# A change to a kernel

A Trainium2 kernel in raw Bass. Each change is traced through the code before it is run; then its result is given, and at the end why.

## The inputs

From the reference program:

~~~python
D_MODEL = 1024
BATCH = 1
SEQ = 1024
DEPTH = 2
GRID_W = 64
CTX_LEN = 256
RET_HEADS = 8
RET_DK = 64
RET_DV = 64
QK_WIDTH = RET_HEADS * RET_DK
RET_WIDTH = RET_HEADS * RET_DV
CONV_CH = 512
CONV_WIDTH = 31
MIX_WIDTH = RET_WIDTH + CONV_CH
D_FF = 4 * D_MODEL
CHUNK = 128
ROPE_BASE = 10000.0
LN_EPS = 1e-5
DEEPNORM_ALPHA = (2 * DEPTH) ** 0.25
DEEPNORM_BETA = (8 * DEPTH) ** -0.25
Q_OFF = 0
K_OFF = Q_OFF + QK_WIDTH
V_OFF = K_OFF + QK_WIDTH
G_OFF = V_OFF + RET_WIDTH
A_OFF = G_OFF + RET_WIDTH
B_OFF = A_OFF + CONV_CH
IN_WIDTH = B_OFF + CONV_CH
kernel_name = 'hybrid_retention_conformer_dit'
_drawn_inputs = setup_inputs
def setup_inputs(seed: int = 0) -> dict:
    key = jax.random.key(seed)
    ks = jax.random.split(key, 22)
    f32 = jnp.float32
    def nrm(k, shape, s):
        return jax.random.normal(k, shape, f32) * s
    base_rate = jnp.log(-jnp.log1p(-(2.0 ** (-5.0 - jnp.arange(RET_HEADS, dtype=f32)))))
    v_scale = jnp.ones((IN_WIDTH,), f32).at[V_OFF:G_OFF].set(DEEPNORM_BETA)
    return {
        'x': nrm(ks[0], (BATCH, SEQ, D_MODEL), 1.0),
        'c': nrm(ks[1], (BATCH, D_MODEL), 1.0),
        'ctx': nrm(ks[2], (BATCH, CTX_LEN, D_MODEL), 1.0),
        'c_ctx': nrm(ks[3], (D_MODEL,), 1.0),
        'w_ada': nrm(ks[4], (DEPTH, D_MODEL, 6 * D_MODEL), 0.5 * D_MODEL ** -0.5),
        'b_ada': nrm(ks[5], (DEPTH, 6 * D_MODEL), 0.01),
        'w_in': nrm(ks[6], (DEPTH, D_MODEL, IN_WIDTH), D_MODEL ** -0.5) * v_scale,
        'ret_log_rate_fwd': base_rate + nrm(ks[7], (DEPTH, RET_HEADS), 0.1),
        'ret_log_rate_bwd': base_rate + nrm(ks[8], (DEPTH, RET_HEADS), 0.1),
        'ret_gn_w': 1.0 + nrm(ks[9], (DEPTH, RET_WIDTH), 0.02),
        'ret_gn_b': nrm(ks[10], (DEPTH, RET_WIDTH), 0.02),
        'conv_w': nrm(ks[11], (DEPTH, CONV_WIDTH, CONV_CH), CONV_WIDTH ** -0.5),
        'conv_b': nrm(ks[12], (DEPTH, CONV_CH), 0.02),
        'conv_ln_w': 1.0 + nrm(ks[13], (DEPTH, CONV_CH), 0.02),
        'conv_ln_b': nrm(ks[14], (DEPTH, CONV_CH), 0.02),
        'w_out': nrm(ks[15], (DEPTH, MIX_WIDTH, D_MODEL), DEEPNORM_BETA * MIX_WIDTH ** -0.5),
        'ln1_w': 1.0 + nrm(ks[16], (DEPTH, D_MODEL), 0.02),
        'ln1_b': nrm(ks[17], (DEPTH, D_MODEL), 0.02),
        'w_ff1': nrm(ks[18], (DEPTH, D_MODEL, D_FF), D_MODEL ** -0.5),
        'w_ff2': nrm(ks[19], (DEPTH, D_FF, D_MODEL), DEEPNORM_BETA * D_FF ** -0.5),
        'ln2_w': 1.0 + nrm(ks[20], (DEPTH, D_MODEL), 0.02),
        'ln2_b': nrm(ks[21], (DEPTH, D_MODEL), 0.02),
    }
def setup_inputs(seed=0):
    import zlib
    import numpy as np
    out = dict(_drawn_inputs(seed))
    spreads = {}
    factors = {'b_ada': 6.312,
     'ret_log_rate_fwd': 22.648,
     'ret_log_rate_bwd': 22.712,
     'ret_gn_w': 41.925,
     'ret_gn_b': 41.938,
     'conv_b': 8.0,
     'conv_ln_w': 34.129,
     'conv_ln_b': 34.402}
    for name, (base, spread) in spreads.items():
        noise = np.random.default_rng([zlib.crc32(name.encode()), seed]).standard_normal(out[name].shape)
        drawn = base * np.exp(spread * noise) if base else spread * noise
        out[name] = jnp.asarray(drawn.astype(out[name].dtype))
    for name, factor in factors.items():
        out[name] = (out[name] * factor).astype(out[name].dtype)
    return out
~~~

## The kernel

This version passes the check below. Parts that the changes do not touch are left out, as marked.

~~~python
from contextlib import ExitStack
import numpy as np
import concourse.bass as bass
from concourse import mybir
from concourse.alu_op_type import AluOpType as ALU
F32 = mybir.dt.float32
F32R = mybir.dt.float32r
ACT = mybir.ActivationFunctionType
AX = mybir.AxisListType
P = 128
D = 1024
KT = D // P
DEPTH = 2
CTX_TILES, LAT_TILES = 2, 8
NT = CTX_TILES + LAT_TILES
NTOK = NT * P
HEADS, DK = 8, 64
PAIRS = HEADS // 2
# ... lines 19 to 24 left out
EPS = 1e-5
# ... lines 26 to 31 left out
IN_UNITS, OUT_UNITS = 24, 8
# ... lines 33 to 40 left out
UNIT_OF = {group: sum(2 if kind == "AB" else 4 for kind, _ in GROUPS[:i]) for i, group in enumerate(GROUPS)}
# ... lines 42 to 48 left out
def mix_in_plan(layer):
# ... lines 50 to 60 left out
        return max(n for n, st in enumerate(steps) if st[:2] == (kind, group[1]))
# ... lines 62 to 68 left out
    rows = []
    while n < len(steps) or posts or len(valued) < PAIRS * len(tiles) or ada or rows:
# ... lines 71 to 87 left out
        else:
# ... lines 89 to 97 left out
            if ada and not evacs:
                plan.append(("ada", *ada[0]))
                g, half = ada.pop(0)
# ... lines 101 to 139 left out
def shape_constants():
# ... lines 141 to 143 left out
    cols = np.stack([-(i + 1), -(P - i), -(P - 1 - i), -i], axis=1)
# ... lines 145 to 149 left out
    one = np.ones((CTX_TILES * P, DK // 2), f)
    rope = np.stack([np.concatenate([one, cos]), np.concatenate([0 * one, sin])], axis=1)
    rope = rope.reshape(NT, P, 2, DK // 2).transpose(1, 0, 2, 3)
    const = np.concatenate([np.eye(P, dtype=f), -np.maximum(dist, 0), -np.maximum(-dist, 0), cols], axis=1)
    return {"const_cols": np.ascontiguousarray(const, dtype=f),
            "const_rope": np.ascontiguousarray(rope, dtype=f)}
def layer_counts(l):
    n = len(tiles_of(l))
    runs = len(chunks_of(l))
    conv_steps, q_tiles, ret_steps = 4 * runs, PAIRS * NT, PAIRS * n
    t_in, t_mlp = (1 + runs if l else runs) * KT, runs * KT
    hidden, shares = 2 * runs * NBLK, 2 * n * NBLK
# ... lines 162 to 175 stand in the diff
        rot_part=4 * q_tiles, rot_done=2 * q_tiles,
# ... lines 177 to 183 stand in the diff
    for name in "y_done y_read y_add".split():
        counts[name] = shares
    pairs = {"g_st": 8 * ret_steps, "o_st": 8 * ret_steps}
    pairs.update({name: 8 * n for name in "o_in g_in cv_in res_in".split()})
    return counts, pairs
def build(nc, x, c, ctx, c_ctx, w_ada, b_ada, w_in, rate_f, rate_b, gn_w, gn_b, conv_w, conv_b,
          cln_w, cln_b, w_out, ln1_w, ln1_b, w_ff1, w_ff2, ln2_w, ln2_b, const_cols, const_rope, out):
    es = ExitStack()
    with es:
        es.enter_context(nc.allow_non_contiguous_dma(reason="small per-channel columns"))
        def sb(name, shape, dt=F32):
            return es.enter_context(nc.sbuf_tensor(name, shape, dt))
        def sem(name):
            return es.enter_context(nc.semaphore(name))
        ada_d = nc.dram_tensor("ada_rows", (DEPTH, 2, 6 * D), F32, kind="Internal").ap()
        o_d = nc.dram_tensor("retention_rows", (DEPTH, NTOK, 512), F32, kind="Internal").ap()
# ... lines 200 to 205 left out
        x_hi, x_lo = x_hl[:, 0], x_hl[:, 1]
# ... lines 207 to 211 left out
        KEEP, Y_SIZE = 656, 6400
        WORK = KEEP + NT * D + Y_SIZE
        work = sb("work", [P, WORK])
# ... lines 215 to 227 left out
        keep = carver(0, KEEP)
        ident = keep(P)
        expo = keep(4)
        neg_half = keep(16)
        decay = keep(2, HEADS)
        q_dec = keep(HEADS, 2)
        k_dec = keep(HEADS, 2)
        k_dec_raw = keep(HEADS, 2)
        c_dec = keep(2, PAIRS)
        cw = keep(4, TAPS)
        cb = keep(4)
        modc = keep(4, 2, KT)
        bn = keep(2, 12)
        mv = keep(2, 2)
        rs = keep(2, 1)
# ... lines 243 to 249 stand in the diff
        m = carver(XA, WORK)
        v_sb = m(NT, P)
        qk_t = m(NT, 2, P)
        kv_u = m(NT, 2, DK)
        state = m(NT, 2, DK)
        u_t = m(2, UT)
        acc = m(NTOK)
        rope = m(NT, 2, DK // 2)
        masks = m(HEADS, P)
# ... lines 259 to 268 left out
        o_out = m(2, P)
        sig = m(512)
        dist = inter.rearrange("p (a b) -> p a b", b=P)
# ... lines 272 to 278 stand in the diff
        sq = y(512)
        z_t = y(512)
        ln1_rows = work[:, YA:YA + 2 * D].rearrange("p (a b) -> p a b", b=D)
        y = carver(YA, WORK)
        gate2 = y(2, D)
# ... lines 284 to 286 left out
        ln2_rows = work[:, YA + 2 * D:YA + 4 * D].rearrange("p (a b) -> p a b", b=D)
# ... lines 288 to 290 left out
        banks = [es.enter_context(nc.psum_tensor(f"bank{i}", [P, 512], F32)) for i in range(8)]
        ps_proj = banks[0:PROJ_BANKS]
# ... lines 293 to 302 left out
        dve_chain, out_st = sem("dve_chain"), sem("out_st")
        x_st = sem("x_st")
        counts, pairs = layer_counts(0)
        S = {name: sem(name) for name in counts}
# ... lines 307 to 314 left out
        BEFORE = [counted_before(l) for l in range(DEPTH)]
# ... lines 316 to 344 left out
        def fetch(act, parity, parts):
            for cols, src in parts:
                dst = raw[:, parity, cols]
                if len(src.shape) == 3:
                    dst = dst.rearrange("p (a b) -> p a b", b=src.shape[2])
# ... lines 350 to 358 left out
        def unit_released(eng, l, u):
            s0 = BEFORE[l]
            if u < IN_UNITS:
                kind, i = group = group_of_unit(u)
                part = u - UNIT_OF[group]
# ... lines 364 to 368 left out
            else:
                g, part = (u - IN_UNITS) // 4, u % 4
# ... lines 371 to 405 left out
        def project(pe, l, u0, t, out_ps, first_tile, last_tile, done, part=slice(0, 512)):
            cols = slice(t * P, (t + 1) * P)
# ... lines 408 to 431 left out
        def beside_ln1(l):
            T, k, turns = tiles_of(l), 0, []
# ... lines 434 to 464 left out
                eng.wait_ge(S["ln1_done"], BEFORE[l]["ln1_done"] + tiles_of(l).index(t_last) + 1)
# ... lines 466 to 477 left out
        def row_of(l, p, t):
            T = tiles_of(l)
            return p * len(T) + T.index(t)
        block = es.enter_context(nc.Block())
        @block.sync
        def _(sp):
# ... lines 484 to 491 left out
            def ada_stored(groups):
                for par in range(2):
                    sp.wait_ge(ada_st[par], 16 * (groups // 2))
            def modulation(l, which, done):
                for i, sec in enumerate((0, 1, 3, 4)[2 * which:2 * which + 2]):
                    for cd in range(2):
                        sp.dma_start(modc[:, 2 * which + i, cd, :], ada_d[l, cd, sec * D:(sec + 1) * D].rearrange("(k p) -> p k", p=P)).then_inc(done, 16)
            def small_loads(l):
                for d, rate in enumerate((rate_f, rate_b)):
# ... lines 501 to 506 stand in the diff
                if g >= ADA_BUFS:
                    sp.wait_ge(ada_row, g - ADA_BUFS + 1)
                ada_load(sp, g)
                ada_bias_load(sp, g)
                if g == ADA_BUFS:
                    sp.dma_start(X[:, 0:CTX_TILES, :], ctx.rearrange("a (t p) d -> p (a t) d", p=P)).then_inc(S["x_in"], 16)
                    sp.dma_start(X[:, CTX_TILES:, :], x.rearrange("a (t p) d -> p (a t) d", p=P)).then_inc(S["x_in"], 16)
# ... lines 514 to 518 left out
            for l in range(DEPTH):
                s0, T = BEFORE[l], tiles_of(l)
                n = len(T)
                if l == 0:
                    small_loads(l)
                else:
                    for i, (t0, nt) in enumerate(chunks_of(DEPTH - 1)):
                        ln_source_ready(sp, l, 0, t0 + nt - 1)
                        rows_at = slice((t0 - CTX_TILES) * P, (t0 - CTX_TILES + nt) * P)
                        sp.dma_start(x_d[rows_at, :].rearrange("(t p) d -> p t d", p=P), X[:, t0:t0 + nt, :]).then_inc(x_st, 16)
                sp.wait_ge(S["split_in"], s0["split_in"] + N_IN0)
                if l:
# ... lines 531 to 536 stand in the diff
                for a in plan:
                    if a[0] == "evac" and steps[a[1]][0] == "Q":
                        _, p, t = steps[a[1]]
                        if has_query(l, t):
                            sp.wait_ge(S["evac_q"], s0["evac_q"] + queries_before(l, q) + 1)
                            sp.dma_start(g_d[l, t * P:(t + 1) * P, p * P:(p + 1) * P], g_out[:, q % 2, :]).then_inc(S["g_st"][q % 2], 16)
                        q += 1
# ... lines 544 to 551 stand in the diff
                            sp.wait_ge(S["conv_op"], s0["conv_op"] + (ct + 1) * TAPS * R)
                            c0 = conv_ranges(l)[0][0]
# ... lines 554 to 559 stand in the diff
                    sp.wait_ge(S["g_st"][par], s0["g_st"] + 16 * (n * PAIRS // 2))
                    sp.wait_ge(S["o_st"][par], s0["o_st"] + 16 * (n * PAIRS // 2))
                sp.wait_ge(S["cv_st"], s0["cv_st"] + 64)
                def residual(j):
                    t = T[j]
                    sp.wait_ge(S["mixtr_done"], s0["mixtr_done"] + j + 1)
# ... lines 566 to 569 left out
                    elif t < CTX_TILES:
# ... lines 571 to 573 left out
                    sp.dma_start(X[:, t, :], src).then_inc(S["res_in"][j % 2], 16)
                for j in range(n):
                    t = T[j]
                    if j >= 2:
                        sp.wait_ge(S["mix_a"], s0["mix_a"] + j - 1)
                        sp.wait_ge(S["cvt_done"], s0["cvt_done"] + j - 1)
                    sp.dma_start(X[:, t, 0:512], o_d[l, t * P:(t + 1) * P, :]).then_inc(S["o_in"][j % 2], 16)
                    sp.dma_start(g_in[:, j % 2, :], g_d[l, t * P:(t + 1) * P, :]).then_inc(S["g_in"][j % 2], 16)
                    sp.dma_start(cv_in[:, j % 2, :, :], cv_d[l, :, :, t * P:(t + 1) * P].rearrange("c p n -> p c n")).then_inc(S["cv_in"][j % 2], 16)
                    if j == 3:
                        for g in range(ada_all - ADA_LATE, ada_all):
# ... lines 585 to 591 stand in the diff
                        modulation(l, 1, S["mod2_in"])
                    if j >= 2:
                        residual(j - 2)
                residual(n - 2)
# ... lines 596 to 601 stand in the diff
                for cd in range(2):
                    sp.dma_start(gate2[:, cd, :], ada_d[l, cd, 5 * D:6 * D].partition_broadcast(P)).then_inc(S["gate2_in"], 16)
                sp.wait_ge(S["h_split"], s0["h_split"] + 2 * len(chunks_of(l)) * NBLK)
                for i, r in enumerate((ln2_w, ln2_b)):
                    sp.dma_start(ln2_rows[:, i, :], r[l].partition_broadcast(P)).then_inc(S["gate2_in"], 16)
                if l + 1 < DEPTH:
                    small_loads(l + 1)
                if l == DEPTH - 1:
                    for j, t in enumerate(T):
                        sp.wait_ge(S["ln2_done"], s0["ln2_done"] + j + 1)
                        sp.dma_start(out[0, (t - CTX_TILES) * P:(t - CTX_TILES + 1) * P, :], X[:, t, :]).then_inc(out_st, 16)
            sp.wait_ge(out_st, 16 * LAT_TILES)
        @block.tensor
        def _(pe):
# ... lines 616 to 631 left out
            for l in range(DEPTH):
                s0, T = BEFORE[l], tiles_of(l)
# ... lines 634 to 636 left out
                def project_step(i):
# ... lines 638 to 645 left out
                    s, cols = slot_of(u), slice(t0 * P, (t0 + nt) * P)
# ... lines 647 to 667 left out
                for a in plan:
# ... lines 669 to 699 left out
                        nc.tensor.matmul(ps_sc[:, 0:2 * P], qk_t[:, t, 1, :], q_diag[:, r % 2, :], start=True, stop=True).then_inc(S["score_done"], 1)
# ... lines 701 to 709 left out
                        nc.tensor.matmul(ps_o[:, P:3 * P], qk_t[:, t, 0, :], s_diag[:, r % 2, :], start=True, stop=True).then_inc(S["val_done"], 1)
                    elif a[0] == "ada":
                        _, g, half = a
# ... lines 713 to 717 left out
                for st in range(n + 3):
                    if st < n:
# ... lines 720 to 722 left out
                        elif st == 0:
                            pe.wait_ge(S["post_evac"], s0["post_evac"] + n * PAIRS)
                            pe.wait_ge(S["u_evac"], s0["u_evac"] + NT * PAIRS)
                            pe.wait_ge(S["prob_done"], s0["prob_done"] + n * PAIRS)
                            pe.wait_ge(S["comb_b"], s0["comb_b"] + n * PAIRS)
# ... lines 728 to 730 left out
                        mm.then_inc(S["cvt_done"], 1)
                        if st < ADA_LATE:
                            for half in range(2):
                                ada_products(pe, ADA_FIRST + ADA_TAIL * (l + 1) - ADA_LATE + st, half)
                    j = st - 3
                    if j >= 0:
                        pe.wait_ge(S["mix_lo"], s0["mix_lo"] + j + 1)
                        if j >= 2:
                            pe.wait_ge(S["z_read"], s0["z_read"] + j - 1)
                        project(pe, l, IN_UNITS, T[j], ps_z[j % 2][:, :], j == 0, j == n - 1, S["z_done"])
# ... lines 741 to 747 stand in the diff
                            pe.wait_ge(ada_row, ADA_FIRST + ADA_TAIL * (l + 1) - ADA_LATE)
                        for k in range(KT):
                            mm = nc.tensor.transpose(ps_m[k // 4][:, (k % 4) * P:(k % 4 + 1) * P], X[:, T[j], k * P:(k + 1) * P], ident)
                        mm.then_inc(S["mixtr_done"], 1)
                for j, steps_now in enumerate(beside_ln1(l)):
                    if j < n:
                        pe.wait_ge(S["z_read"], s0["z_read"] + n + j - 1)
                        project(pe, l, IN_UNITS + 4, T[j], ps_z[j % 2][:, :], j == 0, j == n - 1, S["z_done"])
# ... lines 756 to 760 left out
                def hidden(b, ci, first):
                    t0, nt = chunks[ci]
                    for f in range(2):
# ... lines 764 to 768 left out
                        cols = slice(t0 * P, (t0 + nt) * P)
# ... lines 770 to 778 left out
                def share(b, first):
                    for ti, t in enumerate(T):
                        for half in range(2):
# ... lines 782 to 789 left out
                            for f in range(2):
                                wc = slice(half * 512, (half + 1) * 512)
                                cols = slice(t * P, (t + 1) * P)
# ... lines 793 to 806 left out
        def _(act):
# ... lines 808 to 816 left out
            def modulate_step(l, which, j):
# ... lines 818 to 823 left out
                nc.scalar.activation(mod32[:, j % 2, 0:n * P], tr_bank(which, j)[:, 0:n * P], ACT.Identity,
                                     bias=modc[:, 2 * which, cd, k:k + 1], scale=modc[:, 2 * which + 1, cd, k:k + 1]).then_inc(S["mod_in"], 1)
            for l in range(DEPTH):
                s0, T = BEFORE[l], tiles_of(l)
# ... lines 828 to 840 left out
                for a in plan:
                    if a[0] == "load":
                        load(l, a[1])
                    elif a[0] == "masks":
# ... lines 845 to 852 left out
                        for h in range(2):
                            rows64 = slice(h * DK, (h + 1) * DK)
                            last = nc.scalar.activation(c_dec[rows64, :, :], decay[rows64, :, h::2], ACT.Exp, scale=-float(P))
# ... lines 856 to 897 left out
                    elif a[0] == "post":
# ... lines 899 to 906 left out
                        for h in range(2):
                            r64 = slice(h * DK, (h + 1) * DK)
                            last = nc.scalar.activation(kv_u[r64, t, :, :], ps_u[r64, h * P:(h + 1) * P].rearrange("p (a b) -> p a b", b=DK), ACT.Copy)
                        last.then_inc(S["u_evac"], 1)
                    elif a[0] == "scores":
                        _, p, t = a
                        r = row_of(l, p, t)
                        if r >= 2:
                            act.wait_ge(S["score_done"], s0["score_done"] + r - 1)
                        act.wait_ge(S["post_evac"], s0["post_evac"] + r + 1)
                        for h in range(2):
                            r64 = slice(h * DK, (h + 1) * DK)
                            last = nc.scalar.activation(q_diag[r64, r % 2, h * P:(h + 1) * P], qk_t[r64, t, 0, :], ACT.Copy)
                        last.then_inc(S["qd_done"], 1)
                    elif a[0] == "values":
                        _, p, t = a
                        r = row_of(l, p, t)
                        act.wait_ge(S["scan_op"], s0["scan_op"] + 2 * NT * (p + 1))
                        if r >= 2:
                            act.wait_ge(S["val_done"], s0["val_done"] + r - 1)
                        for h in range(2):
# ... lines 928 to 954 stand in the diff
                load(l, IN_UNITS + 7)
                load(l, IN_UNITS + OUT_UNITS)
                load(l, IN_UNITS + OUT_UNITS + 1)
                act.wait_ge(S["one_added"], s0["one_added"] + 2)
                for turn, steps_now in enumerate(beside_ln1(l)):
# ... lines 960 to 1010 left out
        def _(pool):
            nc.gpsimd.memset(neg_half, -0.5).then_inc(half_set, 1)
            pool.wait_ge(half_set, 1)
            for l in range(DEPTH):
                s0, T = BEFORE[l], tiles_of(l)
# ... lines 1016 to 1024 left out
                for a in plan:
                    if a[0] == "load":
                        split_low(pool, l, a[1])
                    elif a[0] == "evac" and steps[a[1]][0] == "Q":
# ... lines 1029 to 1036 left out
                        dst = qk_rot[:, q % 2, :].rearrange("p (h f e) -> p h f e", h=4, e=2)
                        tmp = rot_tmp.rearrange("p (h f e) -> p h f e", h=4, e=2)
                        if not has_query(l, t):
                            src, dst, tmp = (piece[:, 2:] for piece in (src, dst, tmp))
                        half = [P, 4 if has_query(l, t) else 2, DK // 2]
# ... lines 1042 to 1045 left out
                        for e in range(2):
                            nc.gpsimd.tensor_tensor(dst[:, :, :, e], src[:, :, :, e], cos, ALU.mult).then_inc(S["rot_part"], 1)
                            nc.gpsimd.tensor_tensor(tmp[:, :, :, e], src[:, :, :, 1 - e], sin, ALU.mult).then_inc(S["rot_part"], 1)
                        pool.wait_ge(S["rot_part"], s0["rot_part"] + 4 * (q + 1))
                        nc.gpsimd.tensor_tensor(dst[:, :, :, 0], dst[:, :, :, 0], tmp[:, :, :, 0], ALU.subtract).then_inc(S["rot_done"], 1)
                        nc.gpsimd.tensor_tensor(dst[:, :, :, 1], dst[:, :, :, 1], tmp[:, :, :, 1], ALU.add).then_inc(S["rot_done"], 1)
# ... lines 1052 to 1054 left out
                        kd = k_dec_raw if (l == DEPTH - 1 and t < CTX_TILES) else k_dec
                        by_head = [P, 2, 2, DK]
                        nc.gpsimd.tensor_tensor(v_dec.rearrange("p (h d e) -> p h d e", h=2, d=2),
# ... lines 1058 to 1073 stand in the diff
                        pool.wait_ge(S["gn_aff"], s0["gn_aff"] + 2 * st + 2)
                        pool.wait_ge(S["silu_g"], s0["silu_g"] + st + 1)
                        nc.gpsimd.tensor_tensor(o, o, g_in[:, st % 2, :], ALU.mult).then_inc(S["mix_a"], 1)
# ... lines 1077 to 1080 left out
                def layer_norm_part(ln, done, ln_rows):
                    for st in range(n + 2):
                        if st < n:
# ... lines 1084 to 1086 left out
                            nc.gpsimd.tensor_tensor(rs[:, st % 2, :], mv[:, st % 2, 1:2], neg_half[:, 0:1], ALU.pow).then_inc(S[ln + "_pow"], 1)
# ... lines 1088 to 1112 left out
        def _(dve):
            chained = [0]
            def link(ins):
                chained[0] += 1
                ins.then_inc(dve_chain, 1)
                dve.wait_ge(dve_chain, chained[0])
# ... lines 1119 to 1125 left out
            def split_step(l, which, j):
                s0, base = BEFORE[l], N_IN0 * which
                t0, n, k = in_chunks(l, which)[j]
                cols = slice(t0 * P, (t0 + n) * P)
# ... lines 1130 to 1141 left out
            def ln_shift(l, j, ln):
                dve.wait_ge(S[ln + "_pow"], BEFORE[l][ln + "_pow"] + j + 1)
                nc.vector.scalar_tensor_tensor(shift[:, j % 2, :], mv[:, j % 2, 0:1], -1.0, rs[:, j % 2, :], ALU.mult, ALU.mult).then_inc(S[ln + "_shift"], 1)
            def ln_weight(l, j, ln, ln_rows):
                if by_vector(ln, j):
                    dve.wait_ge(S[ln + "_act"], BEFORE[l][ln + "_act"] + j + 1)
                    xt = X[:, tiles_of(l)[j], :]
                    nc.vector.tensor_tensor(xt, xt, ln_rows[:, 0, :], ALU.mult).then_inc(S[ln + "_x"], 1)
            for l in range(DEPTH):
                s0, T = BEFORE[l], tiles_of(l)
                n = len(T)
                dve.wait_ge(S["small_in"], s0["small_in"] + 96)
                nc.vector.tensor_scalar(modc[:, 1, :, :], modc[:, 1, :, :], 1.0, None, ALU.add).then_inc(S["one_added"], 1)
# ... lines 1155 to 1160 left out
                nc.vector.memset(u_t[:, :, mid:mid + 2 * REACH], 0.0)
                link(nc.vector.memset(u_t[:, :, UT - REACH:UT], 0.0))
                steps, plan = PLANS[l]
# ... lines 1164 to 1169 stand in the diff
                    if a[0] == "evac" and steps[a[1]][0] == "A":
                        i = a[1]
                        _, ct, r = steps[i]
# ... lines 1173 to 1178 left out
                        nc.vector.tensor_tensor(u_t[:, ct % 2, at:at + nt * P], ps_proj[i % PROJ_BANKS][:, 0:nt * P], sig[:, 0:nt * P], ALU.mult).then_inc(S["glu_done"], 1)
                    elif a[0] == "ada_row":
                        ada_bias(a[1])
                    elif a[0] == "masks":
                        dve.wait_ge(S["rope_in"], s0["rope_in"] + 32)
# ... lines 1184 to 1186 left out
                        for h in range(HEADS):
                            link(nc.vector.tensor_scalar(masks[:, h, :], dist[:, 1, :], decay[:, 1, h:h + 1], None, ALU.mult))
                            last = nc.vector.scalar_tensor_tensor(masks[:, h, :], dist[:, 0, :], decay[:, 0, h:h + 1], masks[:, h, :], ALU.mult, ALU.add)
# ... lines 1190 to 1207 left out
                    elif a[0] == "scores":
# ... lines 1209 to 1213 left out
                        nc.vector.tensor_tensor(probs[:, r % 2, :], ps_sc[:, 0:2 * P], masks[:, 2 * p:2 * p + 2, :].rearrange("p a b -> p (a b)"), ALU.mult).then_inc(S["prob_done"], 1)
                    elif a[0] == "values":
                        _, p, t = a
                        r = row_of(l, p, t)
                        dve.wait_ge(S["val_done"], s0["val_done"] + r + 1)
                        if r:
                            dve.wait_ge(S["comb_done"], s0["comb_done"] + r)
                        by_dir = inter.rearrange("p (h d e) -> p h d e", h=2, d=2)
                        nc.vector.tensor_tensor(inter.rearrange("p (a e) -> p a e", e=DK), ps_o[:, P:3 * P].rearrange("p (a e) -> p a e", e=DK),
                                                q_dec[:, 2 * p:2 * p + 2, :].rearrange("p a b -> p (a b)").unsqueeze(2).to_broadcast([P, 4, DK]), ALU.mult).then_inc(S["comb_a"], 1)
                        dve.wait_ge(S["comb_a"], s0["comb_a"] + r + 1)
                        nc.vector.tensor_tensor(by_dir[:, :, 0, :], ps_o[:, 0:P].rearrange("p (h e) -> p h e", h=2),
                                                by_dir[:, :, 0, :], ALU.add).then_inc(S["comb_b"], 1)
                        dve.wait_ge(S["comb_b"], s0["comb_b"] + r + 1)
                        if r >= 2:
# ... lines 1229 to 1239 stand in the diff
                            (tap, r), before = chain[i], s0["conv_op"] + ct * TAPS * R + i
                            if i == 2 * TAPS - 2 and ct:
                                dve.wait_ge(S["cv_st"], s0["cv_st"] + 16 * ct)
# ... lines 1243 to 1246 left out
                            if tap == 0:
                                if ct or i > 1:
                                    dve.wait_ge(S["conv_op"], before - (i == 1))
                                nc.vector.tensor_scalar(acc_ps, taps_in, wcol, cb[:, ct:ct + 1], ALU.mult, ALU.add).then_inc(S["conv_op"], 1)
                            else:
# ... lines 1252 to 1284 stand in the diff
                    if j >= 0:
                        dve.wait_ge(S["z_done"], s0["z_done"] + j + 1)
                        dve.wait_ge(S["res_in"][j % 2], s0["res_in"] + 16 * (j // 2 + 1))
                        nc.vector.tensor_tensor(z_t, banks[2 + j % 2][:, :], gate_row[:, cond_of(T[j]), :], ALU.mult).then_inc(S["z_read"], 1)
                        dve.wait_ge(S["z_read"], s0["z_read"] + j + 1)
                        link(nc.vector.scalar_tensor_tensor(X[:, T[j], 0:512], X[:, T[j], 0:512], ALPHA, z_t, ALU.mult, ALU.add))
                    j = st - 1
# ... lines 1292 to 1299 stand in the diff
                dve.wait_ge(S["mod2_in"], s0["mod2_in"] + 64)
                nc.vector.tensor_scalar(modc[:, 3, :, :], modc[:, 3, :, :], 1.0, None, ALU.add).then_inc(S["one_added"], 1)
                for st, steps_now in enumerate(beside_ln1(l)):
                    if st < n:
                        dve.wait_ge(S["z_done"], s0["z_done"] + n + st + 1)
                        nc.vector.tensor_tensor(z_t, banks[2 + st % 2][:, :], g_in[:, cond_of(T[st]), :], ALU.mult).then_inc(S["z_read"], 1)
                        dve.wait_ge(S["z_read"], s0["z_read"] + n + st + 1)
                        link(nc.vector.scalar_tensor_tensor(X[:, T[st], 512:D], X[:, T[st], 512:D], ALPHA, z_t, ALU.mult, ALU.add))
                        row_stats(st % 2, T[st], S["ln_var"])
                    if 1 <= st <= n:
                        ln_shift(l, st - 1, "ln")
# ... lines 1311 to 1316 left out
                def hidden(b, j, first):
                    t0, nt = chunks[j // 2]
                    cols = slice(t0 * P, (t0 + nt) * P)
# ... lines 1320 to 1387 left out
~~~

## The check

Each version is built for the chip and then run in the instruction-level simulator with its race detector on. The run must end, and the outputs must be finite and agree with the reference within bounds. A version can fail by a data race, a semaphore race, a deadlock, NaN or inf, wrong values, a read of memory that it has not written, or a refusal by the build. The simulator fills memory that was never written with NaN and refuses most reads of bytes that still belong to an earlier tile.

## Change 1, to the kernel above

~~~diff
--- before.py
+++ after.py
@@ -162,14 +162,14 @@
     each = {
         1: "kdec_done mask_arg mask_exp zero_set",
         2: "dec_op one_added",
-        n: "scaled cvt_done cnorm cn_var cn_pow conv_aff gn_cent gn_var gn_pow gn_norm mix_a mix_b mixtr_done "
-           "cn_shift mix_hi mix_lo silu_g sq_done ln_var ln_pow ln_shift ln_act ln1_done ln2_var ln2_pow ln2_shift "
+        n: "scaled cvt_done cnorm cn_var cn_pow mix_a mixtr_done "
+           "cn_shift mix_act mix_hi mix_lo silu_g ln_var ln_pow ln_shift ln_act ln1_done ln2_var ln2_pow ln2_shift "
            "ln2_act ln2_done",
         n // 2: "ln_x ln_own ln2_x ln2_own",
     }
     counts = {name: k for k, names in each.items() for name in names.split()}
     counts.update(
-        x_in=0 if l else 32, small_in=96, mod2_in=64, conv_in=80, rope_in=32, rows_in=96, gate_in=64, gate2_in=64, cv_st=64,
+        x_in=0 if l else 32, small_in=96, mod2_in=64, conv_in=112, rope_in=32, rows_in=64, gate_in=64, gate2_in=64, cv_st=64,
         tr_in=t_in + t_mlp, hi_in=t_in + t_mlp, mod_in=t_in + t_mlp, split_in=t_in + t_mlp, gn_aff=2 * n,
         proj_done=2 * conv_steps + q_tiles, post_evac=ret_steps,
         sig_done=conv_steps, glu_done=conv_steps, conv_op=4 * TAPS * runs, scan_op=2 * NT * PAIRS,
@@ -177,7 +177,7 @@
         z_done=2 * n, z_read=2 * n)
     for name in "qk_ready v_ready vdec_done u_done u_evac".split():
         counts[name] = q_tiles
-    for name in "evac_q qd_done sd_done score_done prob_done val_done comb_a comb_b comb_done".split():
+    for name in "evac_q qd_done sd_done score_done prob_done val_done comb_a comb_b comb_done o_var o_pow o_norm".split():
         counts[name] = ret_steps
     for name in "h_done relu_done h_sq h_high h_split".split():
         counts[name] = hidden
@@ -243,7 +243,11 @@
         shift = keep(2, 1)
         cond = keep(KT, 2)
         cond_s = keep(KT, 2)
-        gstat = keep(2, 3 * HEADS)
+        ostat = keep(2, 12)
+        omv = keep(2, 2, 2)
+        ors = keep(2, 2)
+        clnw = keep(4)
+        clnb = keep(4)
         XA = KEEP
         YA = XA + NT * D
         X = work[:, XA:YA].rearrange("p (t d) -> p t d", d=D)
@@ -272,7 +276,8 @@
         ident_s = o_out[:, 0, :]
         mod32 = carver(YA + 4096, WORK)(2, 512)
         y = carver(YA, WORK)
-        rows = y(4, 512)
+        rows = y(2, 512)
+        conv_act = y(2, 512)
         gate_row = y(2, 512)
         g_in = y(2, 512)
         cv_in = y(2, 4, P)
@@ -501,6 +506,8 @@
                     sp.dma_start(decay[:, d, :], rate[l].partition_broadcast(P)).then_inc(S["small_in"], 16)
                 modulation(l, 0, S["small_in"])
                 sp.dma_start(cb, conv_b[l].rearrange("(k p) -> p k", p=P)).then_inc(S["conv_in"], 16)
+                sp.dma_start(clnw, cln_w[l].rearrange("(k p) -> p k", p=P)).then_inc(S["conv_in"], 16)
+                sp.dma_start(clnb, cln_b[l].rearrange("(k p) -> p k", p=P)).then_inc(S["conv_in"], 16)
                 for ct in range(4):
                     sp.dma_start(cw[:, ct, :], conv_w[l, :, ct * P:(ct + 1) * P].rearrange("w p -> p w")).then_inc(S["conv_in"], 16)
             for g in range(ADA_FIRST):
@@ -531,6 +538,9 @@
                     sp.wait_ge(x_st, 32)
                 sp.dma_start(dist, const_cols[:, P:3 * P].rearrange("p (a b) -> p a b", b=P)).then_inc(S["rope_in"], 16)
                 sp.dma_start(rope, const_rope).then_inc(S["rope_in"], 16)
+                def retention_store(r, p, t):
+                    sp.wait_ge(S["o_norm"], s0["o_norm"] + r + 1)
+                    sp.dma_start(o_d[l, t * P:(t + 1) * P, p * P:(p + 1) * P], o_out[:, r % 2, :]).then_inc(S["o_st"][r % 2], 16)
                 steps, plan = PLANS[l]
                 q = 0
                 R = len(conv_ranges(l))
@@ -544,8 +554,9 @@
                     if a[0] == "values":
                         _, p, t = a
                         r = row_of(l, p, t)
-                        sp.wait_ge(S["comb_done"], s0["comb_done"] + r + 1)
-                        sp.dma_start(o_d[l, t * P:(t + 1) * P, p * P:(p + 1) * P], o_out[:, r % 2, :]).then_inc(S["o_st"][r % 2], 16)
+                        if r:
+                            retention_store(r - 1, *before)
+                        before = (p, t)
                     if a[0] == "taps":
                         _, ct, a0, a1 = a
                         if a1 == TAPS * R:
@@ -554,6 +565,7 @@
                             sp.dma_start(cv_d[l, ct, :, c0:], acc[:, c0:]).then_inc(S["cv_st"], 16)
                     if a[0] == "ada_row":
                         ada_store(a[1])
+                retention_store(n * PAIRS - 1, *before)
                 ada_all = ADA_FIRST + ADA_TAIL * (l + 1)
                 ada_stored(ada_all - ADA_LATE)
                 for par in range(2):
@@ -585,7 +597,7 @@
                             ada_store(g)
                         ada_stored(ada_all)
                     if j == 1:
-                        for i, r in enumerate((gn_w, gn_b, cln_w, cln_b)):
+                        for i, r in enumerate((gn_w, gn_b)):
                             sp.dma_start(rows[:, i, :], r[l].partition_broadcast(P)).then_inc(S["rows_in"], 16)
                         for cd in range(2):
                             sp.dma_start(gate_row[:, cd, :], ada_d[l, cd, 2 * D:2 * D + 512].partition_broadcast(P)).then_inc(S["rows_in"], 16)
@@ -596,6 +608,7 @@
                 residual(n - 1)
                 for cd in range(2):
                     sp.dma_start(g_in[:, cd, :], ada_d[l, cd, 2 * D + 512:3 * D].partition_broadcast(P)).then_inc(S["gate_in"], 16)
+                sp.wait_ge(S["mix_lo"], s0["mix_lo"] + n)
                 for i, r in enumerate((ln1_w, ln1_b)):
                     sp.dma_start(ln1_rows[:, i, :], r[l].partition_broadcast(P)).then_inc(S["gate_in"], 16)
                 sp.wait_ge(S["ln1_done"], s0["ln1_done"] + n)
@@ -741,7 +754,7 @@
                     j = st - 1
                     if 0 <= j < n:
                         pe.wait_ge(S["mix_a"], s0["mix_a"] + j + 1)
-                        pe.wait_ge(S["mix_b"], s0["mix_b"] + j + 1)
+                        pe.wait_ge(S["cnorm"], s0["cnorm"] + j + 1)
                         if j:
                             pe.wait_ge(S["mix_lo"], s0["mix_lo"] + j)
                         else:
@@ -928,27 +941,29 @@
                             r64 = slice(h * DK, (h + 1) * DK)
                             last = nc.scalar.activation(s_diag[r64, r % 2, h * P:(h + 1) * P].rearrange("p (a b) -> p a b", b=DK), state[r64, t, :, :], ACT.Copy)
                         last.then_inc(S["sd_done"], 1)
+                act.wait_ge(S["conv_in"], s0["conv_in"] + 112)
                 for st in range(n + 2):
                     if st < n:
                         act.wait_ge(S["g_in"][st % 2], s0["g_in"] + 16 * (st // 2 + 1))
                         nc.scalar.activation(g_in[:, st % 2, :], g_in[:, st % 2, :], ACT.Silu).then_inc(S["silu_g"], 1)
-                        act.wait_ge(S["gn_cent"], s0["gn_cent"] + st + 1)
-                        if st:
-                            act.wait_ge(S["gn_var"], s0["gn_var"] + st)
-                        nc.scalar.activation(sq, X[:, T[st], 0:512], ACT.Square).then_inc(S["sq_done"], 1)
+                    j = st - 1
+                    if 0 <= j < n:
+                        act.wait_ge(S["mixtr_done"], s0["mixtr_done"] + j + 1)
+                        if j >= 2:
+                            act.wait_ge(S["mix_lo"], s0["mix_lo"] + j - 1)
+                        for k in range(4):
+                            last = nc.scalar.activation(conv_act[:, j % 2, k * P:(k + 1) * P], banks[1][:, k * P:(k + 1) * P], ACT.Silu,
+                                                        bias=clnb[:, k:k + 1], scale=clnw[:, k:k + 1])
+                        last.then_inc(S["mix_act"], 1)
+                    if st < n:
                         act.wait_ge(S["cn_shift"], s0["cn_shift"] + st + 1)
                         nc.scalar.activation(X[:, T[st], 512:D], banks[4 + st % 2][:, :], ACT.Identity,
                                              bias=shift[:, st % 2, :], scale=rs[:, st % 2, :]).then_inc(S["cnorm"], 1)
-                    j = st - 1
                     if 0 <= j < n:
-                        act.wait_ge(S["mixtr_done"], s0["mixtr_done"] + j + 1)
-                        for half in range(2):
-                            dst = x_hi[:, 4 * half:4 * half + 4, T[j] * P:(T[j] + 1) * P]
-                            last = nc.scalar.activation(dst, banks[half][:, :].rearrange("p (a b) -> p a b", b=P), ACT.Copy)
-                        last.then_inc(S["mix_hi"], 1)
-                    if st < n:
-                        act.wait_ge(S["conv_aff"], s0["conv_aff"] + st + 1)
-                        nc.scalar.activation(X[:, T[st], 512:D], X[:, T[st], 512:D], ACT.Silu).then_inc(S["mix_b"], 1)
+                        cols = slice(T[j] * P, (T[j] + 1) * P)
+                        nc.scalar.activation(x_hi[:, 0:4, cols], banks[0][:, :].rearrange("p (a b) -> p a b", b=P), ACT.Copy)
+                        act.wait_ge(S["mix_act"], s0["mix_act"] + j + 1)
+                        nc.scalar.activation(x_hi[:, 4:8, cols], conv_act[:, j % 2, :].rearrange("p (a b) -> p a b", b=P), ACT.Copy).then_inc(S["mix_hi"], 1)
                     if st in (1, 2):
                         load(l, IN_UNITS + 3 + st)
                 load(l, IN_UNITS + 6)
@@ -1058,16 +1073,18 @@
                                                 v_sb[:, t, :].rearrange("p (h e) -> p h e", h=2).unsqueeze(2).to_broadcast(by_head),
                                                 kd[:, 2 * p:2 * p + 2, :].unsqueeze(3).to_broadcast(by_head), ALU.mult).then_inc(S["vdec_done"], 1)
                         q += 1
+                    elif a[0] == "values":
+                        r = row_of(l, *a[1:])
+                        pool.wait_ge(S["o_var"], s0["o_var"] + r + 1)
+                        nc.gpsimd.tensor_tensor(ors[:, r % 2, :], omv[:, r % 2, :, 1], neg_half[:, 0:2], ALU.pow).then_inc(S["o_pow"], 1)
                 for st in range(n + 1):
                     if st < n:
                         pool.wait_ge(S["cn_var"], s0["cn_var"] + st + 1)
                         nc.gpsimd.tensor_tensor(rs[:, st % 2, :], mv[:, st % 2, 1:2], neg_half[:, 0:1], ALU.pow).then_inc(S["cn_pow"], 1)
-                        pool.wait_ge(S["gn_var"], s0["gn_var"] + st + 1)
-                        nc.gpsimd.tensor_tensor(gstat[:, st % 2, 2 * HEADS:], gstat[:, st % 2, HEADS:2 * HEADS], neg_half[:, 0:HEADS], ALU.pow).then_inc(S["gn_pow"], 1)
                         o = X[:, T[st], 0:512]
                         if st == 0:
-                            pool.wait_ge(S["rows_in"], s0["rows_in"] + 96)
-                        pool.wait_ge(S["gn_norm"], s0["gn_norm"] + st + 1)
+                            pool.wait_ge(S["rows_in"], s0["rows_in"] + 64)
+                        pool.wait_ge(S["o_in"][st % 2], s0["o_in"] + 16 * (st // 2 + 1))
                         nc.gpsimd.tensor_tensor(o, o, rows[:, 0, :], ALU.mult).then_inc(S["gn_aff"], 1)
                         pool.wait_ge(S["gn_aff"], s0["gn_aff"] + 2 * st + 1)
                         nc.gpsimd.tensor_tensor(o, o, rows[:, 1, :], ALU.add).then_inc(S["gn_aff"], 1)
@@ -1164,6 +1181,12 @@
                 qn, bs, as_ = ([sum(st[0] == kind for st in steps[:i]) for i in range(len(steps) + 1)] for kind in "QBA")
                 runs = conv_ranges(l)
                 R = len(runs)
+                def head_norm(r):
+                    dve.wait_ge(S["o_pow"], s0["o_pow"] + r + 1)
+                    for h in range(2):
+                        part = o_out[:, r % 2, h * DK:(h + 1) * DK]
+                        last = nc.vector.tensor_scalar(part, part, omv[:, r % 2, h, 0:1], ors[:, r % 2, h:h + 1], ALU.subtract, ALU.mult)
+                    last.then_inc(S["o_norm"], 1)
                 F_ORDER = list(range(NT))
                 B_ORDER = [1, 0] + list(range(NT - 1, CTX_TILES - 1, -1))
                 for a in plan:
@@ -1229,11 +1252,25 @@
                             dve.wait_ge(S["o_st"][r % 2], s0["o_st"] + 16 * (r // 2))
                         nc.vector.tensor_tensor(o_out[:, r % 2, :].rearrange("p (h e) -> p h e", h=2), by_dir[:, :, 0, :],
                                                 by_dir[:, :, 1, :], ALU.add).then_inc(S["comb_done"], 1)
+                        if r:
+                            head_norm(r - 1)
+                        dve.wait_ge(S["comb_done"], s0["comb_done"] + r + 1)
+                        if r >= 2:
+                            dve.wait_ge(S["o_norm"], s0["o_norm"] + r - 1)
+                        for h in range(2):
+                            nc.vector.bn_stats(ostat[:, r % 2, 6 * h:6 * h + 6], o_out[:, r % 2, h * DK:(h + 1) * DK]).then_inc(dve_chain, 1)
+                        chained[0] += 2
+                        dve.wait_ge(dve_chain, chained[0])
+                        for h in range(2):
+                            nc.vector.bn_aggr(omv[:, r % 2, h, :], ostat[:, r % 2, 6 * h:6 * h + 6]).then_inc(dve_chain, 1)
+                        chained[0] += 2
+                        dve.wait_ge(dve_chain, chained[0])
+                        nc.vector.tensor_scalar(omv[:, r % 2, :, 1], omv[:, r % 2, :, 1], EPS, None, ALU.add).then_inc(S["o_var"], 1)
                     elif a[0] == "taps":
                         _, ct, a0, a1 = a
                         chain, lat = conv_chain(l), R - 2
                         if (ct, a0) == (0, 0):
-                            dve.wait_ge(S["conv_in"], s0["conv_in"] + 80)
+                            dve.wait_ge(S["conv_in"], s0["conv_in"] + 112)
                         if a0 == 0:
                             dve.wait_ge(S["glu_done"], s0["glu_done"] + (ct + 1) * R)
                         for i in range(a0, a1):
@@ -1252,33 +1289,18 @@
                                 dve.wait_ge(S["conv_op"], before - (1 if r >= lat else 0))
                                 into = acc[:, at:at + w] if tap == TAPS - 1 else acc_ps
                                 nc.vector.scalar_tensor_tensor(into, taps_in, wcol, acc_ps, ALU.mult, ALU.add).then_inc(S["conv_op"], 1)
+                head_norm(n * PAIRS - 1)
+                dve.wait_ge(S["rows_in"], s0["rows_in"] + 64)
                 for st in range(n + 3):
                     if st < n:
                         t, par = T[st], st % 2
                         ps = banks[4 + par]
-                        o = X[:, t, 0:512].rearrange("p (h e) -> p h e", h=HEADS)
-                        xc = X[:, t, 512:D]
-                        mean, var, rstd = (gstat[:, par, i * HEADS:(i + 1) * HEADS] for i in range(3))
                         dve.wait_ge(S["cvt_done"], s0["cvt_done"] + st + 1)
                         link(nc.vector.bn_stats(bn[:, par, 0:6], ps[:, :]))
                         link(nc.vector.bn_aggr(mv[:, par, :], bn[:, par, 0:6]))
                         nc.vector.tensor_scalar(mv[:, par, 1:2], mv[:, par, 1:2], EPS, None, ALU.add).then_inc(S["cn_var"], 1)
-                        dve.wait_ge(S["o_in"][par], s0["o_in"] + 16 * (st // 2 + 1))
-                        link(nc.vector.tensor_reduce(mean, o, AX.X, ALU.add))
-                        link(nc.vector.tensor_scalar(mean, mean, 1.0 / DK, None, ALU.mult))
-                        nc.vector.tensor_tensor(o, o, mean.unsqueeze(2).to_broadcast([P, HEADS, DK]), ALU.subtract).then_inc(S["gn_cent"], 1)
                         dve.wait_ge(S["cn_pow"], s0["cn_pow"] + st + 1)
                         nc.vector.scalar_tensor_tensor(shift[:, par, :], mv[:, par, 0:1], -1.0, rs[:, par, :], ALU.mult, ALU.mult).then_inc(S["cn_shift"], 1)
-                        dve.wait_ge(S["sq_done"], s0["sq_done"] + st + 1)
-                        link(nc.vector.tensor_reduce(var, sq.rearrange("p (h e) -> p h e", h=HEADS), AX.X, ALU.add))
-                        nc.vector.tensor_scalar(var, var, 1.0 / DK, EPS, ALU.mult, ALU.add).then_inc(S["gn_var"], 1)
-                        if st == 0:
-                            dve.wait_ge(S["rows_in"], s0["rows_in"] + 96)
-                        dve.wait_ge(S["cnorm"], s0["cnorm"] + st + 1)
-                        link(nc.vector.tensor_tensor(xc, xc, rows[:, 2, :], ALU.mult))
-                        nc.vector.tensor_tensor(xc, xc, rows[:, 3, :], ALU.add).then_inc(S["conv_aff"], 1)
-                        dve.wait_ge(S["gn_pow"], s0["gn_pow"] + st + 1)
-                        nc.vector.tensor_tensor(o, o, rstd.unsqueeze(2).to_broadcast([P, HEADS, DK]), ALU.mult).then_inc(S["gn_norm"], 1)
                     if 1 <= st <= ADA_LATE:
                         ada_bias(ADA_FIRST + ADA_TAIL * (l + 1) - ADA_LATE + st - 1)
                     j = st - 3
@@ -1292,8 +1314,8 @@
                     if 0 <= j < n:
                         dve.wait_ge(S["mix_hi"], s0["mix_hi"] + j + 1)
                         cols = slice(T[j] * P, (T[j] + 1) * P)
-                        for half in range(2):
-                            last = nc.vector.tensor_tensor(x_lo[:, 4 * half:4 * half + 4, cols], banks[half][:, :].rearrange("p (a b) -> p a b", b=P),
+                        for half, exact in enumerate((banks[0], conv_act[:, j % 2, :])):
+                            last = nc.vector.tensor_tensor(x_lo[:, 4 * half:4 * half + 4, cols], exact[:, :].rearrange("p (a b) -> p a b", b=P),
                                                            x_hi[:, 4 * half:4 * half + 4, cols].bitcast(F32), ALU.subtract)
                         last.then_inc(S["mix_lo"], 1)
                 dve.wait_ge(S["gate_in"], s0["gate_in"] + 64)
~~~

### Trace

1. Hunks in order, without judgement.
- layer_counts: drops conv_aff, gn_cent, gn_var, gn_pow, gn_norm, mix_b, sq_done; adds mix_act (n) and o_var, o_pow, o_norm (ret_steps); conv_in 80→112, rows_in 96→64.
- keep: gstat becomes ostat, omv, ors, clnw, clnb. Work area: rows(4,512) becomes rows(2,512) + conv_act(2,512).
- SP: loads clnw/clnb; retention_store runs one step late; two row loads go; a mix_lo wait precedes ln1_rows.
- PE: mixtr waits cnorm instead of mix_b.
- ACT: Silu with scale and bias reads banks[1] into conv_act; x_hi halves come from banks[0] and conv_act.
- Pool: ors power per values step; gn_aff waits o_in directly.
- DVE: head_norm, per-head bn_stats/bn_aggr; the old group norm and conv affine go; x_lo takes conv_act for its second half.

2. Space. gstat was 48 floats; ostat 24 + omv 8 + ors 4 + clnw 4 + clnb 4 = 44, so keep shrinks by 4. rows + conv_act = 2048, as before, so gate_row and all later offsets stay put.

3. Counts. conv_in: cb 1, clnw 1, clnb 1, cw 4 = 7 DMAs, 112. rows_in: gn_w, gn_b and two gate rows = 64. o_var, o_pow and o_norm rise once per r; head_norm covers 0..n*PAIRS-2 inside the plan and the last one after it. mix_act and cnorm rise n times. Both `.then_inc(dve_chain, 1)` pairs match `chained[0] += 2`. The table agrees with the code.

4. Does the retention pipeline lock up? At r=0 DVE combines, waits comb_done 1, takes statistics and raises o_var to 1; Pool at values 0 waits for 1 and raises o_pow to 1; SP at r=0 stores nothing. At r=1 DVE runs head_norm(0), waiting o_pow 1, and raises o_norm to 1; SP at r=1 waits o_norm 1 and stores row 0. At r=2 DVE waits o_st[0] ≥ 16, which is row 0's store, issued at SP's earlier entry. At middle r=7, DVE needs o_st[1] ≥ 48, stores 1, 3, 5; store 5 is issued at SP's values 6 after o_norm 6, made by head_norm(5) at DVE's values 6. At the end `head_norm(n * PAIRS - 1)` feeds `retention_store(n * PAIRS - 1, *before)`. Each new wait points to the same or an earlier plan entry, and all engines walk one plan. No cycle is visible.

5. Do the two slots race? omv and ostat slot r%2 are rewritten at r. Before that, `dve.wait_ge(S["o_norm"], s0["o_norm"] + r - 1)` says head_norm(r-2) is complete, and that had waited for o_pow, Pool's read. ors slot r%2 is written by Pool after o_var r+1, which follows the same wait, so DVE's old read is over. For o_out, the combine waits for the DMA of r-2; bn_stats waits comb_done r+1; head_norm(r-1) works after the chain wait of r-1. Only h=1 of head_norm increments; VectorE is strict FIFO and, by the Trainium skill's VectorE page, the next op starts once the pipe has emptied. The EPS op reads omv after its chain wait. Every pair is ordered.

6. Group norm values. Each 64-wide head gets mean and variance from bn_stats/bn_aggr, EPS is added, and Pool raises to -0.5: `neg_half[:, 0:2]` against `omv[:, r % 2, :, 1]`, both [P,2], SBUF only, legal for Pool. head_norm computes (o-mean)*rstd with two fp32 pointer scalars. Rows 0 and 1 then apply weight and bias in the mix. That equals the old centred form. ors, omv and ostat are each written before the first read.

7. Who covers the removed waits on X? Pool formerly waited gn_norm, which stood behind o_in; now `pool.wait_ge(S["o_in"][st % 2], ... 16 * (st // 2 + 1))`. At st=0 this is 16, at st=5 48 on slot 1. The next DMA on that slot, j+2, is issued after mix_a j+1, so no foreign increment meets the wait. The o_d read itself follows all o_st waits at SP.

8. Mix loop by hand. ACT st=0: Silu g_in[0], wait cn_shift 1, cnorm raises to 1. PE st=1: cvt(1), then mixtr 0 after mix_a 1 and cnorm 1. ACT st=1: Silu, wait mixtr_done 1, four Silus from banks[1], mix_act 1, wait cn_shift 2 (DVE st=1 produces it before its mix_hi wait), cnorm 2, then x_hi and mix_hi 1. DVE st=1 then makes mix_lo 1; PE st=2 waits that for mixtr 1. At st=5 ACT waits mixtr_done 5, needing mix_lo 4 (DVE st=4) and mix_a 5 (Pool st=4, whose silu_g 5 came at ACT st=4); cn_shift 6 needs cvt_done 6, which PE issues before mixtr 4. At st=n, mix_hi n and mix_lo n finish. No loop of waits.

9. PSUM banks. Lines naming ps_m's banks are left out; the readers use banks[0] and banks[1]. ACT's banks[1] reads end with mix_act, which ACT awaits before mix_hi; DVE reads banks[0] only after mix_hi; PE rewrites after mix_lo j. ACT's banks[0] copy carries no increment but precedes the mix_hi op on a strict-FIFO engine. No shared-bank overlap arises.

10. conv_act hazards. Slot j%2 is rewritten at j≥2 after `mix_lo ... + j - 1`, i.e. DVE's read of j-2. ln1_rows spans YA..YA+2048, exactly rows plus conv_act: could its DMA land early? `sp.wait_ge(S["mix_lo"], s0["mix_lo"] + n)` closes it, covering ACT's read through mix_hi and Pool's rows through mix_a. The first write overlays retention buffers such as masks; mixtr_done 1 needs mix_a 1, hence rows_in, which SP issues after every o_st and cv_st. DVE's gate_in wait needs mix_lo n, raised earlier by DVE itself, so it cannot stick.

11. Conv values. cnorm is a normalised row; mixtr puts channel k*128+p on partition p, matching "(k p) -> p k" of clnw/clnb. Silu(scale*in+bias) then equals the former affine and Silu. `exact[:, :]` is [P,512] for both sources and rearranges to [P,4,128]. x_lo = exact - x_hi holds for both halves.

12. Reuse of shift, rs and mv at st+2: DVE at st+1 waited mix_hi st+1, which ACT raises after cnorm st+1. Next-layer clnw loads follow ln1_done and h_split. The DVE rows_in wait before the loop also stands ahead of gate_row's read; SP issues those rows at j==1 before any mix_a wait, needing nothing of DVE later than the last head_norm, already issued.

13. Left-out lines could still name a removed semaphore or use ident_s, an alias of o_out slot 0; nothing printed shows a clash. The riskiest new access is the DMA into ln1_rows over conv_act, closed by SP's mix_lo + n wait; next is ors reuse, closed by the o_norm + r - 1 wait. No fault was found, so a pass is expected.

Verdict before the run: it passes the check (chance of passing: 85 in 100).

### Result

The version passed the check. It also gave the right result on a Trainium2 chip.

## Why change 1 passed

A near version failed with a data race:

~~~text
RaceCondition: Single-core race (core 0)
WRITE(work) without proper synchronization with prior op WRITE(work) which is Activation instruction #609, but this WRITE is only synchronized with Activation instructions through #608. The current op is SDMA packets on HWDGE queue of SP (qSPDynamicHW) engines 0,1,2,3,4,5,6,7,8,9,10,11,12,13,14,15 (#198 on engine 0).
Prior Instruction I-9169 : ACT Activation wait:S[mix_lo]>=8 out=[dt.float32@work_set+12432:[[17296, 128], [1, 128]]] in=[dt.float32@bank1_set:[[512, 128], [1, 128]], dt.float32@work_set+516:[[17296, 128], [1, 1]], dt.float32@work_set+512:[[17296, 128], [1, 1]], 0] func=ActivationFunctionType.Silu 
[cut]
~~~

From that version to this one:

~~~diff
--- before.py
+++ after.py
@@ -609,4 +609,5 @@
                 for cd in range(2):
                     sp.dma_start(g_in[:, cd, :], ada_d[l, cd, 2 * D + 512:3 * D].partition_broadcast(P)).then_inc(S["gate_in"], 16)
+                sp.wait_ge(S["mix_lo"], s0["mix_lo"] + n)
                 for i, r in enumerate((ln1_w, ln1_b)):
                     sp.dma_start(ln1_rows[:, i, :], r[l].partition_broadcast(P)).then_inc(S["gate_in"], 16)
~~~

The easiest place to break is the tail of the mix loop. `conv_act = y(2, 512)` now occupies the second half of the area that `rows = y(4, 512)` filled, and `ln1_rows = work[:, YA:YA + 2 * D]` covers the same 2048 floats per partition. The area's second half used to be written by row DMAs on SP's own queue; now ACT's `nc.scalar.activation(conv_act[:, j % 2, ...], banks[1]...` writes it for every tile, the last one late in the loop.

The line that keeps it right is `sp.wait_ge(S["mix_lo"], s0["mix_lo"] + n)`. The last mix_lo follows mix_hi, which follows all of ACT's conv_act writes, and it is DVE's own last read of conv_act.

The near version lacks only that line. Its message names the prior write as Activation I-9169, a Silu from `bank1_set` into `work_set` with a wait on `S[mix_lo]>=8`, and the unordered write as a DMA on `qSPDynamicHW`. SP was synchronised with ACT only through #608, one short of #609. The message does not print the DMA's destination, but the Silu's output at `work_set+12432` is `conv_act[:, 1, 0:128]` (YA is 10896), which lies inside `ln1_rows[:, 1, :]`, and the added wait stands directly before the `ln1_rows` loads, so those are the writer. The rule, that a DMA's write to bytes which a compute engine wrote before needs proper synchronization with that write, comes from the message.

The trace in hindsight. The forecast was right. Step 10 decided it: it asked whether the ln1_rows DMA could land early over conv_act and closed it with the mix_lo wait, the very line the near version lacks. No conclusion is false. Step 5 leans too far on the VectorE page: that page also says that an op which is not held starts before the pipe has emptied, so the single increment in `head_norm` rests on in-order execution alone. Step 9 rests partly on left-out lines for ps_m's banks, and step 13 leaves open removed names and ident_s; the pass settles both for the build and the simulator, and the chip run gave the right result.

To carry over. When a buffer filled by one engine's DMAs is replaced by one that a compute engine writes until late in a loop, check every later DMA into an overlapping view for a wait on the last write and last read of the new buffer.
